# A change to a kernel

A Trainium2 kernel in raw Bass. Each change is traced through the code before it is run; then its result is given, and at the end why.

## The inputs

From the reference program:

~~~python
D_MODEL = 1024
BATCH = 1
SEQ = 1024
DEPTH = 2
CTX_LEN = 256
GRID_W = 64
MIX_W = D_MODEL
FOURIER_W = MIX_W // 4
FOURIER_GROUPS = 4
FOURIER_GD = FOURIER_W // FOURIER_GROUPS
POOL_W = MIX_W // 4
POOL_WINDOWS = (2, 4, 8, 16)
POOL_GD = POOL_W // len(POOL_WINDOWS)
ATTN_W = MIX_W - FOURIER_W - POOL_W
QK_DIM = 64
V_DIM = 2 * QK_DIM
N_HEADS = ATTN_W // V_DIM
QK_W = N_HEADS * 2 * QK_DIM
Q_BLOCK = 128
ROPE_THETA = 10000.0
EPS = 1e-6
A_OFF = 0
B_OFF = A_OFF + FOURIER_W
Q_OFF = B_OFF + POOL_W
K_OFF = Q_OFF + QK_W
V_OFF = K_OFF + QK_W
G_OFF = V_OFF + ATTN_W
IN_W = G_OFF + MIX_W
DEPTH_2 = 1
CHUNK = 64
SUB = 16
N_SUB = CHUNK // SUB
A_HEADS = 8
A_DK = 128
A_KEY = A_HEADS * A_DK
A_DV = D_MODEL // A_HEADS
B_HEADS = 4
B_KEY = D_MODEL // 2
B_DK = B_KEY // B_HEADS
B_DV = D_MODEL // B_HEADS
B_RANK = 16
B_GATE_NORM = 16.0
C_HEADS = 8
C_DK = 128
C_KEY = C_HEADS * C_DK
C_DV = D_MODEL // C_HEADS
C_CONV = 4
C_QKV = 2 * C_KEY + D_MODEL
D_FF = 4 * D_MODEL
def setup_inputs(seed=0):
    out = dict(first_inputs(seed))
    for name, value in second_inputs(seed + 1).items():
        if name != "x":
            out[name + "_2"] = value
    return out
def setup_inputs(seed=0):
    import zlib
    import numpy as np
    out = dict(_drawn_inputs(seed))
    spreads = {}
    factors = {'qk_norm_g': 8.0, 'lam_vecs': 2.81, 'subln_g': 3.789}
    for name, (base, spread) in spreads.items():
        noise = np.random.default_rng([zlib.crc32(name.encode()), seed]).standard_normal(out[name].shape)
        drawn = base * np.exp(spread * noise) if base else spread * noise
        out[name] = jnp.asarray(drawn.astype(out[name].dtype))
    for name, factor in factors.items():
        out[name] = (out[name] * factor).astype(out[name].dtype)
    return out
~~~

## The kernel

This version passes the check below. Parts that the changes do not touch are left out, as marked.

~~~python
from contextlib import ExitStack, contextmanager
import math
import concourse.bass as bass
import concourse.mybir as mybir
F32 = mybir.dt.float32
F32R = mybir.dt.float32r
ALU = mybir.AluOpType
ACT = mybir.ActivationFunctionType
AX = mybir.AxisListType
P = 128
D = 1024
KD = D // P
SEQ, CTX = 1024, 256
NT, NTC = SEQ // P, CTX // P
# ... lines 15 to 19 left out
HEADS, QK, DV = 4, 64, 128
# ... lines 21 to 41 left out
    before = nc.snapshot_sems()
# ... lines 43 to 45 left out
def modulations(C):
# ... lines 47 to 50 left out
    with ExitStack() as st:
# ... lines 52 to 54 left out
        HALF = P // 2
# ... lines 56 to 142 left out
        def _(pe):
# ... lines 144 to 151 left out
            for m in range(0, N, 2):
# ... lines 153 to 156 left out
                for k in range(KD):
                    for n in (m, m + 1):
                        half = slice(HALF * (n % 2), HALF * (n % 2 + 1))
                        mm = pe.matmul(ps[half, n % NB, :], sc[:, k, :], w[:, n % NB, k, :], start=(k == 0), stop=(k == KD - 1))
# ... lines 161 to 203 left out
def norm_project(C, tag, x_in, norms, segs, gains=(), next_loads=None):
# ... lines 205 to 208 left out
    with ExitStack() as st:
# ... lines 210 to 247 left out
        part = lambda ap, half, t: ap[:, half * KH:(half + 1) * KH, t * P:(t + 1) * P]
# ... lines 249 to 263 left out
        def _(pe):
            def product(s, kh, j, u):
                for k in range(KH):
                    kk = kh * KH + k
                    for q, (first, second) in enumerate(((0, 0), (0, 1), (1, 0))):
# ... lines 269 to 272 left out
                        else:
                            cc, half = j // 2, j % 2
                            lhsT, rhs = w[:, kh, k, cc * P:(cc + 1) * P], h[:, kk, half * CH:(half + 1) * CH]
# ... lines 276 to 457 left out
        def _(sp):
# ... lines 459 to 479 left out
            def step(s, i, b, target, chunk):
# ... lines 481 to 484 left out
                for j in range(s["per"]):
# ... lines 486 to 494 left out
                    else:
                        cc, half = j // 2, j % 2
                        dst = s["out"][ds((s["group"] * i + b) * CH + cc * P, P), half * CH:(half + 1) * CH]
# ... lines 498 to 522 left out
def seven_products(C, x_in, first, groups, gains):
# ... lines 524 to 526 left out
    NOPS, UN = 7, 14
    PAD, JOBS = 16, 3 * C_HEADS
    XS = (0, 4, 1, 3, 6, 5, 2)
    NQ = len(groups)
    NU = UN * NQ
    with ExitStack() as st:
# ... lines 533 to 620 left out
        blk = lambda half, t: ((0, 1), (6, 2))[t // 4][half]
        part = lambda x, half, t: x[blk(half, t)][:, :, (t % 4) * P:(t % 4 + 1) * P]
# ... lines 623 to 1060 left out
        def _(dve):
# ... lines 1062 to 1097 left out
                    return
                i, u = g % UN // 2, g % 2
                dve.wait_ge(s_hi, g + 1)
                dve.tensor_tensor(tl[:, g % 2], (R11, T, R21, R12, R22, R11, R21)[i][:, 2 * u:2 * u + 2], th[:, g % 2], ALU.subtract).then_inc(s_lo, 1)
            def T1(q):
                for b in range(2):
                    dve.wait_ge(s_R[b], 16 * (q + 1))
                dve.tensor_tensor(R12, R12, R11, ALU.subtract).then_inc(s_T1, 1)
            def T2(q):
                dve.wait_ge(s_R[3], 16 * (q + 1))
                dve.drain()
                dve.tensor_tensor(T[:], R22, R12, ALU.subtract).then_inc(s_T2, 1)
            def T3(q):
                dve.drain()
                dve.tensor_tensor(R11, T[:], R11, ALU.subtract).then_inc(s_T3, 1)
            def T4(q):
                dve.drain()
                dve.tensor_tensor(R21, R21, T[:], ALU.subtract).then_inc(s_T4, 1)
            def joined(q, i, j):
                dve.wait_ge(s_pm, 4 * (NOPS * q + i) + j + 1)
                if i == 1:
                    dve.wait_ge(s_U, 4 * q + j + 1)
                product = ps[:, 4 * ((NOPS * q + i) % 2) + j, :]
                if i == 1 or i == 3:
                    to = (U2 if i == 1 else U1)[:, j, :]
                else:
                    n = out_n(q, i, j)
                    dve.wait_ge(s_st[n % SG], 16 * (n // SG))
                    to = stg[:, n % SG, :]
                dve.tensor_tensor(to, (U2 if i in (3, 6) else U1)[:, j, :], product, ALU.add).then_inc(s_C, 1)
                if i == 5:
                    dve.tensor_tensor(U2[:, j, :], U2[:, j, :], product, ALU.add).then_inc(s_C, 1)
            def log_decay(n):
                dve.wait_ge(s_ln, n + 1)
                dve.scalar_tensor_tensor(cv[:], z, 0.0, cv[:], ALU.min, ALU.subtract).then_inc(s_lt, 1)
                if n < A_HEADS:
                    dve.drain()
                    dve.tensor_tensor(z, cv[:], z, ALU.subtract).then_inc(s_kz, 1)
            def other_taps(n):
                dve.wait_ge(s_tap, n + 1)
                for tap in (1, 2, 3):
                    if tap > 1:
                        dve.drain()
                    e = dve.scalar_tensor_tensor(cv[:], taken(tap), weight(n, tap), cv[:], ALU.mult, ALU.add)
                e.then_inc(s_cv, 1)
            for i in range(2):
                scaled(i)
            for i in range(NT):
                shape(i)
                if i == 0:
                    for kh in range(2):
                        split(kh, 0)
                if i + 2 < NT:
                    scaled(i + 2)
            split(0, 1)
            for u in range(1, NB, 2):
                take(0, u)
            split(1, 1)
            unit_lo(0)
            unit_lo(1)
            dve.wait_ge(s_nh, 1)
            dve.tensor_tensor(narrow_lo[:], narrow[:], narrow_hi[:], ALU.subtract).then_inc(s_nl, 1)
            dve.wait_ge(s_T, NT)
            dve.wait_ge(s_lA, NT)
            sub, add = ALU.subtract, ALU.add
            chain(T[:], (xh[0][:], None), (xh[6][:], sub), (xl[0][:], add), (xl[6][:], sub)).then_inc(s_sum, 1)
            sum_lo(1, 5, T[:])
            chain(U1[:], (xh[6][:], None), (xh[2][:], add), (xl[6][:], add), (xl[2][:], add)).then_inc(s_sum, 1)
            chain(U2[:], (U1[:], None), (xh[0][:], sub), (xl[0][:], sub)).then_inc(s_sum, 1)
            sum_lo(2, 4, U2[:])
            T1(0)
            chain(T[:], (xh[1][:], None), (U2[:], sub), (xl[1][:], add)).then_inc(s_sum, 1)
            for u in range(1, NB, 2):
                take(1, u)
            sum_lo(3, 3, U1[:])
            sum_lo(4, 6, T[:])
            T2(0)
            for g in range(NU):
                q, i, u = g // UN, g % UN // 2, g % 2
                if g % UN == 2:
# ... lines 1178 to 1188 stand in the diff
                        joined(q, i, j)
                if g == 4:
                    dve.wait_ge(s_ab, 1)
                    dve.tensor_copy(C.ab[:], ps[:, 4, 0:NT * 2 * RANK].rearrange("p (t n) -> p t n", n=2 * RANK)[:, :, RANK:2 * RANK]).then_inc(s_abt, 1)
                if g in job_at and u == 0:
                    other_taps(job_at[g])
                if g - 1 in job_at and u == 0:
                    other_taps(job_at[g - 1])
                if g - 1 in keys_at:
                    log_decay(keys_at[g - 1])
def prepare_space(C, l):
    nc, ins = C.nc, C.ins
    tiles = NT if l == DEPTH - 1 else NTA
    NR = 3
    F = Shared()
    F.NR = NR
    sizes = lambda s: 4 * math.prod(s[1:])
    own = [("flip", [P, P]), ("G1n", [P, 2, P]), ("ytx", [P, 2, 2, CH + 8]), ("rev", [P, 2, FW]), ("dftc", [P, 2, NTC, CTX]),
           ("band", [P, 5, 4, P]), ("wfb", [P, 2, P]), ("wpb", [P, 2, P]), ("psc", [P, 2, P]), ("G", [P, 2, 2, P]),
           ("ytc", [P, 2, 2, CTX]), ("sq", [P, 2, 2 * 512]), ("ss", [P, 2, 16]), ("rs", [P, 2, 16]), ("nrm", [P, 2, 2 * 512]),
           ("t1", [P, 2 * 512]), ("mixf", [P, tiles, 2 * FW]), ("dft1", [P, NT, CH])]
    early = [("ab", [P, tiles, 2 * FW]), ("dft0", [P, NT, CH]), ("raw", [P, NR, 2 * 512]), ("nyq", [P, 8]), ("chan", [P, 2, P]),
             ("gq", [P, 2, QK]), ("cg", [P, 2, NT, QK]), ("sg", [P, 2, NT, QK])]
    kept = 4 * (2 * HEADS * (SEQ + CTX))
    busy = 4 * (2 * KD * (SEQ + CTX) + 3 * KD * CH + 4 * CH)
    with ExitStack() as st:
        sb = lambda n, s: st.enter_context(nc.sbuf_tensor(f"f{l}_{n}", s, F32))
        sb("kept", [P, kept // 4])
        F.tensors = [sb(n, s) for n, s in own]
        sb("busy", [P, (busy - kept - sum(sizes(s) for n, s in own)) // 4])
        F.tensors += [sb(n, s) for n, s in early]
    ab, dft0, raw, nyq, chan, gq, cg, sg = F.tensors[len(own):]
    sem = lambda n: nc.alloc_semaphore(f"f{l}_{n}")
    F.s_rope = sem("rope_loaded")
    F.s_raw = [sem(f"qk_loaded{b}") for b in range(NR)]
    F.s_ab = sem("ab_loaded")
    F.s_tab = sem("tables_loaded")
    F.s_dft = [sem(f"dft_loaded{b}") for b in range(2)]
    def load_dft(sp, g):
        sp.dma_start((dft0, F.tensors[len(own) - 1])[g][:], ins["t_dft_x"][g].rearrange("(k p) n -> p k n", p=P)[:, :, 0:CH]).then_inc(F.s_dft[g], 16)
    F.load_dft = load_dft
    def rows_ab(sp, t0, t1):
        sp.dma_start(ab[:, t0:t1], C.p_dram[t0 * P:t1 * P, 0:2 * FW].rearrange("(t p) n -> p t n", p=P)).then_inc(F.s_ab, 16)
    def first_columns(sp):
        load_dft(sp, 0)
        rows_ab(sp, 0, NT)
        sp.dma_start(nyq[:, 0:1], ins["t_nyq"]).then_inc(F.s_ab, 16)
        sp.dma_start(gq[:].rearrange("p a b -> p (a b)"),
                     ins["qk_norm_g"][l].rearrange("a b -> (a b)").partition_broadcast(P)).then_inc(F.s_rope, 16)
        for q in range(2):
            for w in range(2):
                sp.dma_start((cg, sg)[q][:, w], ins["t_rope"][q].rearrange("(t p) n -> p t n", p=P)).then_inc(F.s_rope, 16)
        sp.dma_start(chan[:], ins["t_chan"].rearrange("g p n -> p g n")).then_inc(F.s_tab, 16)
    def queries_keys(sp):
        for n in range(NR):
            sp.dma_start(raw[:, n], C.p_dram[n * P:(n + 1) * P, Q0:Q0 + 1024]).then_inc(F.s_raw[n], 16)
    def context_rows(sp):
        if tiles > NT:
            rows_ab(sp, NT, tiles)
    F.next_loads = (first_columns, queries_keys, context_rows)
    return F
def prepare(C, l, F):
    nc, ins = C.nc, C.ins
    last = l == DEPTH - 1
    tiles = NT if last else NTA
    NR = F.NR
    with ExitStack() as st:
        sem = lambda n: nc.alloc_semaphore(f"f{l}_{n}")
        (flip, G1n, ytx, rev, dftc, band, wfb, wpb, psc, G, ytc, sq, ss, rs, nrm, t1, mixf, dft1,
         ab, dft0, raw, nyq, chan, gq, cg, sg) = F.tensors
        dft = (dft0, dft1)
        ps = st.enter_context(nc.psum_tensor(f"f{l}_ps", [P, 8, CH], F32))
        py = lambda d: ps[:, d % 2, :]
        pg = ps[:, 2, :].rearrange("p (g c n) -> p g c n", g=2, c=2)
        pp = lambda t: ps[:, 2 + t % 2, 0:2 * P].rearrange("p (c n) -> p c n", c=2)
        po = lambda t: ps[:, 2 + at[t] % 2, :]
        pn = lambda c: ps[:, 2 + c, 0:1]
        pr = lambda t: ps[:, t % 2, 0:FW]
        pt = lambda n: ps[:, 4 + 2 * (n % 2):6 + 2 * (n % 2), :].rearrange("p b (k n) -> p (b k) n", n=P)
        s_rope, s_raw, s_ab, s_tab, s_dft = F.s_rope, F.s_raw, F.s_ab, F.s_tab, F.s_dft
# ... lines 1269 to 1292 left out
        HALF = NT // 2
# ... lines 1294 to 1584 left out
def attention_out(C, l, x_in, x_out):
# ... lines 1586 to 1590 left out
    with ExitStack() as st:
# ... lines 1592 to 1701 left out
        def _(pe):
# ... lines 1703 to 1760 left out
            def product(t, half, part):
                if part == 0:
                    if 2 * t + half > 0:
                        pe.wait_ge(s_up, 2 * t + half)
                    if half == 0:
# ... lines 1766 to 1768 left out
                cols = slice(half * CH, (half + 1) * CH)
# ... lines 1770 to 1775 left out
            for n in range(HEADS * (tiles + 2)):
# ... lines 1777 to 1784 left out
                to, half, part = out_piece(t, h)
                if 0 <= to < tiles:
                    product(to, half, part)
# ... lines 1788 to 1790 left out
        def _(act):
# ... lines 1792 to 1807 left out
            def take_y(t):
                for r in range(2):
                    act.wait_ge(s_t, ring_y[t] + r + 1)
                    if t >= 2 and r == 0:
                        act.wait_ge(s_po, 2 * (t - 1))
                    act.copy(yTh[:, t % 2, 4 * r:4 * r + 4, :].rearrange("p a b -> p (a b)"), tp(r)).then_inc(s_tc, 1)
# ... lines 1814 to 1820 left out
            for n in range(HEADS * (tiles + 2)):
# ... lines 1822 to 1825 left out
                if h == 2 and 1 <= t <= tiles:
                    take_y(t - 1)
# ... lines 1828 to 1840 left out
        def _(dve):
# ... lines 1842 to 1906 left out
            def update(t, half):
                b, c = t % 2, slice(half * CH, (half + 1) * CH)
                dve.wait_ge(s_po, 2 * t + half + 1)
                if t in (0, NT) and half == 0:
# ... lines 1911 to 1913 left out
                if half == 0:
                    dve.wait_ge(s_x[b], 16 * (t // 2 + 1))
                e = dve.tensor_tensor(xt[:, b, c], xt[:, b, c], up[:], ALU.add)
                if half == 1:
# ... lines 1918 to 1922 left out
            def split_y(t):
                for r in range(2):
                    dve.wait_ge(s_tc, ring_y[t] + r + 1)
                    two = (slice(None), t % 2, slice(4 * r, 4 * r + 4))
                    dve.tensor_tensor(yTl[two], tp(r).rearrange("p (a b) -> p a b", b=P), yTh[two], ALU.subtract).then_inc(s_yl, 1)
            maxima(0)
            for n in range(HEADS * (tiles + 2)):
# ... lines 1930 to 1932 left out
                if h == 2 and 1 <= t <= tiles:
                    split_y(t - 1)
# ... lines 1935 to 1940 left out
                to, half, part = out_piece(t, h)
                if part == 1 and 0 <= to < tiles:
                    update(to, half)
# ... lines 1944 to 2999 left out
def closing(C, out):
# ... lines 3001 to 3003 left out
    NQ = FF // D
    NOPS, UN, ADDS = 7, 14, 28
# ... lines 3006 to 3016 left out
    with ExitStack() as st:
# ... lines 3018 to 3047 left out
        quarter = lambda x, half, kh: x[:, kh * KH:(kh + 1) * KH, half * CH:(half + 1) * CH]
# ... lines 3049 to 3300 left out
                    pe.wait_ge(s_xl, READY[n])
                for u in range(2):
                    units_ready(n, u)
                    for j in range(4):
                        if u == 0:
                            bank_free(n, j)
                        if n == 0 and u == 1 and j == 2:
                            turn_normed(NT - 1)
                        mm = triples(n, u, j, slice(j * P, (j + 1) * P))
                        if u == 1:
                            mm.then_inc(s_pm, 1)
                    if u == 0:
                        mm.then_inc(s_u0, 1)
            n = 2 * NP - 1
            for u in range(2):
                units_ready(n, u)
            for j in range(4):
                bank_free(n, j)
                for u in range(2):
                    mm = triples(n, u, j, slice(j * P, (j + 1) * P))
                mm.then_inc(s_pm, 1)
        @block.scalar
        def _(act):
            def take_y(t):
                if t >= 2:
                    act.wait_ge(s_o, 2 * (t - 1))
                act.wait_ge(s_T, t + 1)
                act.copy(yh[:, t % 2], pt).then_inc(s_Tc, 1)
            def square(t):
                act.wait_ge(s_o, 2 * t + 2)
                if t >= 2:
                    act.wait_ge(s_mo, t - 1)
                act.drain()
                act.activation(junk[:], flat(po(t)), ACT.Square, accum_out=ms2[:, t % 2, 0:1]).then_inc(s_sm, 1)
            def norm_rows(t):
                act.wait_ge(s_xf, t + 1)
                if t > 0:
                    act.wait_ge(s_nT, t)
                act.activation(xs[:], xr[:, t % 2, :], ACT.Square, accum_out=nms[:, t % 2, 0:1]).then_inc(s_nm, 1)
                act.wait_ge(s_nr, t + 1)
                act.activation(xs[:], xr[:, t % 2, :], ACT.Copy, scale=nms[:, t % 2, 1:2]).then_inc(s_nx, 1)
            def norm_take(t):
                act.wait_ge(s_nT, t + 1)
                for k in range(KD):
                    to = A[t // HT][k // KH][:, k % KH, (t % HT) * P:(t % HT + 1) * P]
                    e = act.activation(to, pn[:, k, :], ACT.Copy, scale=C.mlp_scale[:, 0, k:k + 1])
                e.then_inc(s_nc, 1)
            def x_hi(b, src):
                act.copy(xh[b][:], src[:]).then_inc(s_xh, 1)
            def unit_hi(n):
                if n >= ALL:
                    return
                unit_used(act, n - (2 if n < UP + 4 else 4))
                q, i = n // UN, n % UN // 2
                if n < UP:
                    ready, count = ((s_R[0], 16 * (q + 1)), (s_R[2], 16 * (q + 1)), (s_T2, q + 1), (s_T1, q + 1), (s_R[3], 16 * (q + 1)), (s_T3, q + 1), (s_T4, q + 1))[i]
                else:
                    ready, count = ((s_R[0], 16 * (q + 1)), (s_R[2], 16 * (q + 1)), (s_T2, q + 1), (s_T4, q + 1), (s_T3, q + 1), (s_T1, q + 1), (s_R[3], 16 * (q + 1)))[i]
                act.wait_ge(ready, count)
                act.copy(w_hi(n), source(n)).then_inc(s_hi, 1)
                if n >= UP:
                    v = n - UP
                    f = v // UN
                    ready, count = ((s_H[0], 16 * (f + 1)), (s_H[1], 16 * (f + 1)), (s_S2, f + 1), (s_H[3], 16 * (f + 1)), (s_S3, f + 1), (s_S1, f + 1), (s_S4, f + 1))[i]
                    act.wait_ge(ready, count)
                    act.copy(h_hi(v), hidden(v)).then_inc(s_hh, 1)
            def partial(q, j):
                act.wait_ge(s_pm, 4 * NOPS * q + j + 1)
                if q > 0:
                    act.wait_ge(s_C, ADDS * (q - 1) + added[5] + 2 * j + 1)
                else:
                    act.wait_ge(s_sum, 4)
                act.copy(U1[:, j, :], tile(NOPS * q, j)).then_inc(s_U, 1)
            def relu(q, i, j):
                act.wait_ge(s_C, ADDS * q + added[i] + (2 * j if i == 5 else j) + 1)
                act.activation(stg[:, j, :], stg[:, j, :], ACT.Relu).then_inc(s_r, 1)
            def row_sums(t, half, rows):
                act.activation(waste, rows[:, t % HT, :], ACT.Square, accum_out=ms[:, t, half:half + 1]).then_inc(s_sq, 1)
                act.drain()
            act.wait_ge(C.s_w_out, 16)
# ... lines 3381 to 3387 stand in the diff
                if t >= 2:
                    norm_take(t - 2)
                if t == NT - 2:
                    act.drain()
                    x_hi(0, A11)
                if t == NT - 1:
                    act.wait_ge(s_T, NT)
                    unit_hi(0)
# ... lines 3396 to 3403 stand in the diff
            for n in range(ALL):
                q, i, u = n // UN, n % UN // 2, n % 2
                if n < UP:
                    unit_hi(n + 2)
                else:
                    if n == UP:
                        act.wait_ge(s_pm, 4 * NP)
                        act.wait_ge(s_C, base)
                        for x in range(4):
                            act.wait_ge(s_st[x], 16 * 4 * NQ)
                        unit_hi(n + 2)
                        unit_hi(n + 3)
                    unit_hi(n + 4)
                if n == 0:
                    norm_take(NT - 1)
                elif n == 1:
                    act.wait_ge(s_sum, 3)
                    x_hi(4, A11)
                elif n == 2:
                    x_hi(3, S1)
                elif n == 3:
                    x_hi(2, A22)
                elif n == 4:
                    x_hi(5, A21)
                elif n == 5:
                    act.wait_ge(s_xl, 6)
                    x_hi(6, S4)
                if u == 1 and q < NQ:
                    for j in range(4):
                        if i == 0:
                            partial(q, j)
                        elif i in (1, 4, 5, 6):
                            relu(q, i, j)
                if u == 1 and q == NQ:
                    for j in range(4):
                        act.wait_ge(s_pm, 4 * (NP + i) + j + 1)
                        act.copy(acc[i][:, j, :], tile(NP + i, j)).then_inc(s_C, 1)
                if u == 1 and q == 2 * NQ - 1:
                    if i == 2:
                        act.wait_ge(s_u2, 1)
                        for t in range(HT):
                            row_sums(t, 0, c11)
                    elif i == 4:
                        for t in range(HT, NT):
                            act.wait_ge(s_c21, t - HT + 1)
                            row_sums(t, 0, p4)
                    elif i == 5:
                        for t in range(HT, NT):
                            act.wait_ge(s_c22, t - HT + 1)
                            row_sums(t, 1, u6)
                    elif i == 6:
                        for t in range(HT):
                            act.wait_ge(s_C, last + 24 + t + 1)
                            row_sums(t, 1, p3)
        @block.gpsimd
        def _(pool):
            def norm_root(t):
                pool.wait_ge(s_nm, t + 1)
                inverse_root(C, pool, nms[:, t % 2, 1:2], nms[:, t % 2, 0:1], D).then_inc(s_nr, 1)
            def row_root(t, sums):
                pool.wait_ge(s_sq, sums)
                pool.tensor_tensor(ms[:, t, 2:3], ms[:, t, 0:1], ms[:, t, 1:2], ALU.add)
# ... lines 3466 to 3474 stand in the diff
                pool.wait_ge(s_r, n + 1)
                x = stg[:, n % 4, :]
                pool.tensor_tensor(x, x, x, ALU.mult).then_inc(s_q, 1)
            for n in range(16 * NQ):
                squared(n)
            for t in range(HT, NT):
                row_root(t, HT + t + 1)
            for t in range(HT):
                row_root(t, 3 * HT + t + 1)
        @block.vector
        def _(dve):
            def tail_y(t):
                dve.wait_ge(s_ss, t + 1)
                dve.drain()
                dve.scalar_tensor_tensor(mo[:], flat(po(t)), ms2[:, t % 2, 1:2], ypost[:], ALU.mult, ALU.mult).then_inc(s_mo, 1)
                dve.drain()
                dve.wait_ge(s_x[t % 2], 16 * (t // 2 + 1))
                dve.tensor_tensor(xr[:, t % 2, :], xr[:, t % 2, :], mo[:], ALU.add).then_inc(s_xf, 1)
            def x_lo(n, b, src):
                dve.wait_ge(s_xh, n)
                dve.tensor_tensor(xl[b][:], src[:], xh[b][:], ALU.subtract).then_inc(s_xl, 1)
            def x_sums(cols, ready):
                c = lambda x: x[:, :, cols]
                for to, a, b, op in ((S1, A21, A22, ALU.add), (A21, A11, A21, ALU.subtract), (A11, S1, A11, ALU.subtract)):
                    e = dve.tensor_tensor(c(to), c(a), c(b), op)
                    if ready:
                        e.then_inc(s_sum, 1)
                    dve.drain()
            def fourth_sum(cols):
                return dve.tensor_tensor(S4[:, :, cols], A12[:, :, cols], A11[:, :, cols], ALU.subtract)
            def unit_lo(n):
                if n >= ALL:
                    return
                dve.wait_ge(s_hi, n + 1)
                dve.tensor_tensor(w_lo(n), source(n), w_hi(n), ALU.subtract).then_inc(s_lo, 1)
                if n >= UP:
                    v = n - UP
                    dve.wait_ge(s_hh, v + 1)
                    dve.tensor_tensor(h_lo(v), hidden(v), h_hi(v), ALU.subtract).then_inc(s_hl, 1)
            def T1(q):
                for b in range(2):
                    dve.wait_ge(s_R[b], 16 * (q + 1))
                dve.tensor_tensor(R12, R12, R11, ALU.subtract).then_inc(s_T1, 1)
            def T2(q):
                dve.wait_ge(s_R[3], 16 * (q + 1))
                dve.drain()
                dve.tensor_tensor(T[:], R22, R12, ALU.subtract).then_inc(s_T2, 1)
            def T3(q):
                dve.drain()
                dve.tensor_tensor(R11, T[:], R11, ALU.subtract).then_inc(s_T3, 1)
            def T4(q):
                dve.wait_ge(s_R[2], 16 * (q + 1))
                dve.drain()
                dve.tensor_tensor(R21, R21, T[:], ALU.subtract).then_inc(s_T4, 1)
            def sums(n):
                at = (0, 1, 3, 5) if n < UP else (-1, -1, 1, 3)
                q = n // UN
                if n % UN == at[0]:
                    T1(q)
                elif n % UN == at[1]:
                    T2(q)
                elif n % UN == at[2]:
                    T4(q)
                elif n % UN == at[3]:
                    T3(q)
                if q >= NQ - 1 and q + 1 < 2 * NQ:
                    if n % UN == UN - 2:
                        T1(q + 1)
                    elif n % UN == UN - 1:
                        T2(q + 1)
            def hidden_sums(n):
                at = n - (UP - UN)
                f, k = at // UN, at % UN
                if at < 0:
                    return
                if f < NQ and k in (9, 10):
                    for b in (0, 2, 3):
                        dve.wait_ge(s_H[b], 16 * (f + 1))
                    dve.drain()
                    if k == 9:
                        dve.tensor_tensor(HS[:], H21[:], H22[:], ALU.add).then_inc(s_S1, 1)
                    else:
                        dve.tensor_tensor(H21[:], H11[:], H21[:], ALU.subtract).then_inc(s_S3, 1)
                if f < NQ and k == (13 if f == 0 else 11):
                    dve.drain()
                    dve.tensor_tensor(H11[:], HS[:], H11[:], ALU.subtract).then_inc(s_S2, 1)
                if n == UP or (0 < f < NQ and k == 13):
                    dve.drain()
                    dve.tensor_tensor(H12[:], H12[:], H11[:], ALU.subtract).then_inc(s_S4, 1)
            def joined(q, i, j):
                n = NOPS * q + i
                dve.wait_ge(s_pm, 4 * n + j + 1)
                dve.wait_ge(s_U, 4 * q + j + 1)
                if i == 2 or i == 3:
                    to = (U2 if i == 2 else U1)[:, j, :]
                else:
                    k = 16 * q + 4 * [x[0] for x in OUTS].index(i) + j
                    if k >= 4:
                        dve.wait_ge(s_st[j], 16 * (k // 4))
                    to = stg[:, j, :]
                dve.tensor_tensor(to, (U2 if i in (3, 6) else U1)[:, j, :], tile(n, j), ALU.add).then_inc(s_C, 1)
                if i == 5:
                    dve.tensor_tensor(U2[:, j, :], U2[:, j, :], tile(n, j), ALU.add).then_inc(s_C, 1)
            def gathered(f, i, j):
                n = NP + NOPS * f + i
                dve.wait_ge(s_pm, 4 * n + j + 1)
                to = acc[i][:, j, :]
                dve.tensor_tensor(to, to, tile(n, j), ALU.add).then_inc(s_C, 1)
            def gain(rows, half):
                dve.tensor_tensor(rows[:], rows[:], post[:, half * CH:(half + 1) * CH].unsqueeze(1).to_broadcast(quad), ALU.mult)
            def final(n, t, first, second):
                dve.wait_ge(s_rs, n + 1)
                j = t % HT
                x = xrow(t)
                dve.tensor_tensor(second[:, j, :], second[:, j, :], post[:, CH:], ALU.mult)
                dve.scalar_tensor_tensor(x[:, 0:CH], first[:, j, :], ms[:, t, 3:4], x[:, 0:CH], ALU.mult, ALU.add)
                dve.drain()
                dve.scalar_tensor_tensor(x[:, CH:], second[:, j, :], ms[:, t, 3:4], x[:, CH:], ALU.mult, ALU.add).then_inc(s_fx, 1)
            def split_y(t):
                dve.wait_ge(s_Tc, t + 1)
                if t >= 2:
                    dve.wait_ge(s_o, 2 * (t - 1))
                dve.tensor_tensor(yl[:, t % 2], pt, yh[:, t % 2], ALU.subtract).then_inc(s_Tl, 1)
            for half in range(2):
# ... lines 3599 to 3605 stand in the diff
                    split_y(t + 1)
                if t == NT - 2:
                    x_lo(1, 0, A11)
                if t == NT - 1:
                    dve.wait_ge(s_o, 2 * NT - 2)
                    unit_lo(0)
                    dve.wait_ge(s_o, 2 * NT - 1)
                    x_lo(2, 1, A12)
                    dve.wait_ge(s_o, 2 * NT)
                    unit_lo(1)
                tail_y(t)
            early, late = slice(0, 3 * P), slice(3 * P, CH)
            dve.wait_ge(s_nc, NT - 1)
            x_sums(early, False)
            for n in range(ALL):
                q, i, u = n // UN, n % UN // 2, n % 2
                if n < UP:
                    unit_lo(n + 2)
                else:
                    if n == UP:
                        unit_lo(n + 2)
                        unit_lo(n + 3)
                    unit_lo(n + 4)
                sums(n)
                hidden_sums(n)
                if n == 0:
                    for x in range(2):
                        dve.wait_ge(s_xst[x], 16 * HT)
                    dve.wait_ge(s_nx, NT)
                    fourth_sum(early)
                    dve.wait_ge(s_nc, NT)
                    x_sums(late, True)
                    fourth_sum(late).then_inc(s_sum, 1)
                elif n == 1:
                    x_lo(3, 4, A11)
                elif n == 2:
                    x_lo(4, 3, S1)
                elif n == 3:
                    x_lo(5, 2, A22)
                elif n == 4:
                    x_lo(6, 5, A21)
                elif n == 5:
                    x_lo(7, 6, S4)
                if u == 1 and q < NQ and i >= 1:
                    dve.drain()
                    for j in range(4):
                        joined(q, i, j)
                elif u == 1 and NQ < q:
                    f = q - NQ
                    if f == 1 and i == 0:
                        dve.wait_ge(s_C, base + ADDS)
                    if f == NQ - 1 and i == 6:
                        dve.wait_ge(s_xr, 16 * NT)
                        dve.wait_ge(s_sq, 2 * HT)
                        gain(p4, 0)
                        dve.drain()
                    for j in range(4):
                        gathered(f, i, j)
                        if f == NQ - 1 and i == 6:
                            final(j, HT + j, p4, u6)
                    if f == NQ - 1 and i in (1, 2):
                        dve.drain()
                        if i == 1:
                            dve.tensor_tensor(c11[:], c11[:], a1[:], ALU.add).then_inc(s_c11, 1)
                        else:
                            dve.tensor_tensor(u6[:], u6[:], a1[:], ALU.add).then_inc(s_u2, 1)
                    if f == NQ - 1 and i == 3:
                        dve.drain()
                        dve.tensor_tensor(p3[:], p3[:], u6[:], ALU.add)
                        dve.tensor_tensor(p4[:], p4[:], u6[:], ALU.add)
                    if f == NQ - 1 and i == 4:
                        dve.drain()
                        for j in range(4):
                            dve.tensor_tensor(p4[:, j, :], p4[:, j, :], p7[:, j, :], ALU.add).then_inc(s_c21, 1)
                        dve.tensor_tensor(u6[:], u6[:], p7[:], ALU.add)
                        dve.wait_ge(s_fp, 16)
                        dve.wait_ge(s_sq, HT)
                        gain(c11, 0)
                    if f == NQ - 1 and i == 5:
                        dve.drain()
# ... lines 3686 to 3737 left out
def tables():
# ... lines 3739 to 3765 left out
    half = QK // 2
    inv = (10000.0 ** (-np.arange(0, half, 2, dtype=f) / half)).astype(f)
# ... lines 3768 to 3857 left out
~~~

## The check

Each version is built for the chip and then run in the instruction-level simulator with its race detector on. The run must end, and the outputs must be finite and agree with the reference within bounds. A version can fail by a data race, a semaphore race, a deadlock, NaN or inf, wrong values, a read of memory that it has not written, or a refusal by the build. The simulator fills memory that was never written with NaN and refuses most reads of bytes that still belong to an earlier tile.

## Change 1, to the kernel above

~~~diff
--- before.py
+++ after.py
@@ -1178,11 +1178,11 @@
                     T3(q)
                 elif g % UN == 4:
                     T4(q)
-                elif g % UN == 12 and q + 1 < NQ:
-                    T1(q + 1)
                 elif g % UN == 13 and q + 1 < NQ:
                     T2(q + 1)
                 unit_lo(g + 2)
+                if g % UN == 12 and q + 1 < NQ:
+                    T1(q + 1)
                 if u == 1 and i >= 1:
                     dve.drain()
                     for j in range(4):
@@ -3381,7 +3381,8 @@
             for half in range(2):
                 for kh in range(2):
                     act.copy(wh[half][kh][:], quarter(w, half, kh)).then_inc(s_wh, 1)
-            take_y(0)
+                if half == 0:
+                    take_y(0)
             for t in range(NT):
                 if t + 1 < NT:
                     take_y(t + 1)
@@ -3396,8 +3397,10 @@
                     unit_hi(1)
                     act.wait_ge(s_o, 2 * NT - 1)
                     x_hi(1, A12)
+                if t == NT - 1:
+                    norm_rows(t - 1)
                 square(t)
-                if t >= 1:
+                if 1 <= t < NT - 1:
                     norm_rows(t - 1)
             norm_take(NT - 2)
             norm_rows(NT - 1)
@@ -3466,9 +3469,11 @@
                 pool.drain()
                 inverse_root(C, pool, ms[:, t, 3:4], ms[:, t, 2:3], D).then_inc(s_rs, 1)
             for t in range(NT):
+                if t == NT - 1:
+                    norm_root(t - 1)
                 pool.wait_ge(s_sm, t + 1)
                 inverse_root(C, pool, ms2[:, t % 2, 1:2], ms2[:, t % 2, 0:1], D).then_inc(s_ss, 1)
-                if t >= 1:
+                if 1 <= t < NT - 1:
                     norm_root(t - 1)
             norm_root(NT - 1)
             def squared(n):
@@ -3599,7 +3604,8 @@
                 for kh in range(2):
                     dve.wait_ge(s_wh, 2 * half + kh + 1)
                     dve.tensor_tensor(quarter(wl, half, kh), quarter(w, half, kh), wh[half][kh][:], ALU.subtract).then_inc(s_wl, 1)
-            split_y(0)
+                if half == 0:
+                    split_y(0)
             dve.wait_ge(s_post, 16)
             for t in range(NT):
                 if t + 1 < NT:
~~~

### Trace

Step 1, the hunks in order.
- Hunk 1, `seven_products`, Vector queue: `T1(q + 1)` at `g % UN == 12` moves from before `unit_lo(g + 2)` to after it. It touches R11, R12, tl, th, `s_R[0]`, `s_R[1]`, `s_T1`, `s_hi`, `s_lo`.
- Hunk 2, `closing`, Scalar queue: `take_y(0)` moves between the half 0 and half 1 weight copies. It touches yh, pt, `s_T`, `s_Tc`, `s_wh`.
- Hunk 3, Scalar: at t = 7, `norm_rows(6)` precedes `square(7)`. It touches xs, nms, junk, ms2, `s_nm`, `s_nx`, `s_sm`.
- Hunk 4, GpSimd: at t = 7, `norm_root(6)` precedes the root of ms2. It touches `s_nr`, `s_ss`.
- Hunk 5, Vector: `split_y(0)` moves between the halves of the wl subtractions. It touches yl, `s_Tl`, `s_wl`.

Step 2, hunk 1, data. At g = 12, q = 0, `unit_lo(14)` has i = 0, u = 0 after the modulus: it reads R11 and th slot 0 and writes tl slot 0. `T1(1)` computes `dve.tensor_tensor(R12, R12, R11, ALU.subtract)`. Both only read R11, and they write different tensors, so swapping them changes no value. The next reader of R12 is `T2(1)` at g = 13, which runs `dve.drain()` before `R22 - R12`. The Trainium skill warns in its VectorE page that the automatic pipeline flush does not make a same-engine read-after-write safe; the explicit drain stands here, so that hazard is covered. No `joined` falls between, because u = 0 at g = 12.

Step 3, hunk 1, progress. Could `unit_lo(14)` now wait for something that T1 feeds? It waits for `s_hi >= 15`, the Scalar split of unit 14, which is R11 itself. T1's result feeds unit i = 3 (R12, g = 20 and 21) and, through T2, unit i = 1 (T, g = 16 and 17). Both are later. If unit 14's slots wait for unit 12, that needs `unit_lo(12)`, issued at g = 10. Banks for i = 6 have the parity of i = 4, whose `joined` calls ran at g = 9. Nothing printed asks for `s_T1` of q + 1 this early. The Scalar and TensorE loops of this function are left out. On the last pass, q + 1 = NQ, so T1 is skipped and `unit_lo` gets g + 2 = NU.

Step 4, hunks 2 and 5 together. The queues are now:
- Scalar: wh copy 1, wh copy 2, `take_y(0)`, wh copy 3, wh copy 4.
- Vector: wait 1, wait 2, `split_y(0)`, wait 3, wait 4.

`take_y(0)` waits for `s_T >= 1` only. `split_y(0)` waits for `s_Tc >= 1`, which Scalar gives after wh 2, already the order Vector consumes. There is no cycle between these two. A cycle would need TensorE to demand `s_wh` or `s_wl` above 2 before its first y transpose. That TensorE part is left out; the printed lines show no such demand, and the transpose of y takes no wh operand by its nature. Counts stay 4 for `s_wh`, 4 for `s_wl` and 1 for the first y tile.

Step 5, does the early `s_Tl` let TensorE overwrite pt too soon? `split_y(0)` increments on the instruction that reads pt, and it already waited for the Scalar read through `s_Tc`. Both readers are therefore finished when `s_Tl` reaches 1. yh slot 0 and yl slot 0 are next written at t = 2, under `s_o >= 2`, which is unchanged.

Step 6, hunks 3 and 4, the semaphore chain at t = 7. Scalar runs `norm_take(5)` (`s_nT >= 6`), `unit_hi(0)`, `unit_hi(1)`, the wait `s_o >= 15`, `x_hi(1, A12)`, then `norm_rows(6)`. That needs:
- `s_xf >= 7`, from `tail_y(6)`. It needs `s_ss >= 7`, given by GpSimd at t = 6.
- `s_nT >= 6`, already met by `norm_take(5)`.
- `s_nr >= 7`. GpSimd at t = 7 starts with `norm_root(6)`, waiting for `s_nm >= 7`, which Scalar has just given.

Had only the Scalar queue been swapped, Scalar would wait for `s_nr` 7 while GpSimd waited for `s_sm` 8. Both were swapped, so that cycle is absent. Then `square(7)` gives `s_sm` 8, GpSimd gives `s_ss` 8, and `tail_y(7)` proceeds.

Step 7, the Vector side of the same moment. `tail_y(6)` sits before iteration 7's waits for `s_o` 14, 15 and 16, so it does not depend on them. In iteration 6 it follows `x_lo(1, 0, A11)`, which needs `s_xh` 1 from Scalar's t = 6 iteration. Product 7 needs po slot 1, last read by `tail_y(5)`. No wait returns to Scalar.

Step 8, small buffers. `norm_rows(6)` uses nms slot 0 and `square(7)` uses ms2 slot 1 under `s_mo >= 6`, which is `tail_y(5)`, the last user of that slot. For t = 1 to 6 the condition `1 <= t < NT - 1` keeps the old order. Row 6 is handled once and row 7 after the loop, so no count is doubled or missed. GpSimd's `inverse_root` calls stay serial on its queue; its body is not printed.

Step 9, PSUM. TensorE may now transpose row 6 into pn while Scalar squares po(7). Do pn and po(7) share a bank? In the old order `norm_rows(t-1)` released the same transpose while Vector could still be in `tail_y(t)` reading po(t), with nothing ordering the two. The same bank pair was already used together by TensorE and another reader, so disjoint banks are implied by the printed waits. The PSUM collision rule is met.

Step 10, xs against junk. After `s_nx` 7 TensorE reads xs while `square(7)` writes `junk[:]`. Formerly every square came after a `norm_take` that waited for the previous transpose. The declarations are left out. The names are separate tensors in use, and nothing printed shows an overlap. This stays the main residual risk.

Step 11, later dependants. `x_sums(early)` waits for `s_nc >= 7`, given by `norm_take(6)`, which still follows `square(7)` on Scalar. `fourth_sum` waits for `s_nx >= 8`, given after the loop. Neither loses cover for the moved square.

Step 12, weighing. All moved waits find their increments, values are unchanged, and the paired swaps agree across engines. The riskiest new access is TensorE's read of xs beside `square(7)`; the distinct names `xs[:]` and `junk[:]` close it. Behind it comes a hidden TensorE order around the first y transpose. The forecast is a pass.

Verdict before the run: it passes the check (chance of passing: 87 in 100).

### Result

The version passed the check. It also gave the right result on a Trainium2 chip.

## Why change 1 passed

A near version deadlocked:

~~~text
DeadlockException: Deadlock detected!
simulate(): machine quiescent with 7 timeline(s) still parked — deadlock:
  Core 0: ACT waits for PL, PL waits for ACT.
  The program has branches, so an instruction said to be still to come may never run.
  Core 0: ACT is stuck at I-37247 (Activation, kernel.py:3341): z_norm_rs (Sem178) is 6 and must be >= 7. PL I-38098 (TensorScalarPtr, kernel.py:39) would add 1, but comes 9 instructions after I-38088, where PL is stuck; 1 more instruction would add to it.
[cut]
~~~

From that version to this one:

~~~diff
--- before.py
+++ after.py
@@ -3470,7 +3470,9 @@
                 inverse_root(C, pool, ms[:, t, 3:4], ms[:, t, 2:3], D).then_inc(s_rs, 1)
             for t in range(NT):
+                if t == NT - 1:
+                    norm_root(t - 1)
                 pool.wait_ge(s_sm, t + 1)
                 inverse_root(C, pool, ms2[:, t % 2, 1:2], ms2[:, t % 2, 0:1], D).then_inc(s_ss, 1)
-                if t >= 1:
+                if 1 <= t < NT - 1:
                     norm_root(t - 1)
             norm_root(NT - 1)
~~~

The easiest place to break was the last trip, t = 7. Scalar now runs `norm_rows(6)` before `square(7)`. `norm_rows(6)` waits at `act.wait_ge(s_nr, t + 1)`, so for `s_nr` 7, and only after it can `square(7)` raise `s_sm` to 8.

GpSimd serves its queue in order. Its added `if t == NT - 1: norm_root(t - 1)` stands before `pool.wait_ge(s_sm, t + 1)`. `norm_root(6)` needs only `s_nm` 7, which the first activation of `norm_rows(6)` has given. It raises `s_nr` to 7, Scalar goes on to `square(7)`, and `s_sm` 8 lets the ms2 root follow. The guard `1 <= t < NT - 1` keeps row 6 from being done twice.

The near version lacks those lines, so GpSimd meets `s_sm >= 8` first. The message agrees: ACT is stuck at I-37247 with `z_norm_rs` at 6, needing 7, and the increment, I-38098, comes after I-38088, where PL is stuck. The message says PL waits for ACT; that I-38088 is the `s_sm` wait is likely, since its line is cut.

The deciding rule comes from code and message: two in-order queues must not each take one of these two semaphores before giving the one that the other waits for. The chip's right result was reported separately from the simulator's pass.

The trace in hindsight. The forecast was right. Step 6 decided it, and it also named the near version's cycle, `s_nr` 7 against `s_sm` 8.

Step 10 is false in "every square came after a `norm_take`": `if t >= 2: norm_take(t - 2)` puts none before `square(0)` or `square(1)`. The claim holds for squares 2 to 7.

Step 4 on TensorE's demand for `s_wh` and `s_wl`, step 7 on the po slot, step 9 on banks, and step 10 on xs and junk rested on left-out lines. The pass settles that the simulator found no cycle, race or wrong value there; the check as described names no test for bank conflicts; the chip's right result is a separate observation.

To carry over. When a change moves a wait ahead of an increment on one in-order queue, check that the partner queue gives what is waited for before it waits for that increment, and that each row is still handled exactly once.
